# A change to a kernel

A Trainium2 kernel in Tile. Each change is traced through the code before it is run; then its result is given, and at the end why.

## The inputs

From the reference program:

~~~python
D_MODEL = 1024
BATCH = 1
SEQ = 256
DEPTH = 1
MEM_LEN = 256
SSM_WIDTH = 512
SSM_GROUP = 16
SSM_GROUPS = SSM_WIDTH // SSM_GROUP
SSM_STATE = 64
DSA_HEADS = 8
DSA_HEAD_DIM = 64
IDX_HEADS = 4
IDX_DIM = 64
IDX_TOPK_MAX = 256
Q_BLOCK = 128
MEM_HEADS = 4
MEM_HEAD_DIM = 128
N_BRANCHES = 3
ROPE_THETA = 10000.0
N_GROUPS = 4
EXPERTS_PER_GROUP = 8
N_EXPERTS = N_GROUPS * EXPERTS_PER_GROUP
TOP_K_EXPERTS = 2
EXPERT_FF = 512
EPS = 1e-6
IN_SPLITS = (SSM_WIDTH, DSA_HEADS * DSA_HEAD_DIM, DSA_HEAD_DIM, DSA_HEAD_DIM, IDX_HEADS * IDX_DIM, IDX_DIM, IDX_HEADS, MEM_HEADS * MEM_HEAD_DIM, N_BRANCHES * D_MODEL)
IN_COLS = sum(IN_SPLITS)
kernel_name = 'hybrid_s5_dsa_memxattn_hmoe'
F32 = jnp.float32
~~~

The reference program's inputs, by name, type and shape:

~~~text
x: float32 [1, 256, 1024]
mem: float32 [1, 256, 1024]
positions: int32 [1, 256]
g_mix: float32 [1, 1024]
g_mem: float32 [1, 1024]
w_in: float32 [1, 1024, 5060]
lam_re: float32 [1, 32, 64]
lam_im: float32 [1, 32, 64]
log_dt: float32 [1, 32]
b_re: float32 [1, 32, 64, 16]
b_im: float32 [1, 32, 64, 16]
c_re: float32 [1, 32, 16, 64]
c_im: float32 [1, 32, 16, 64]
d_skip: float32 [1, 512]
w_glu: float32 [1, 512, 512]
g_q: float32 [1, 64]
g_k: float32 [1, 64]
g_qm: float32 [1, 128]
g_km: float32 [1, 128]
w_mem_kv: float32 [1, 1024, 1024]
w_up_ssm: float32 [1, 512, 1024]
w_up_dsa: float32 [1, 512, 1024]
w_up_mem: float32 [1, 512, 1024]
w_out: float32 [1, 1024, 1024]
g_ffn: float32 [1, 1024]
w_group: float32 [1, 1024, 4]
b_group: float32 [1, 4]
w_expert: float32 [1, 1024, 32]
b_expert: float32 [1, 4, 8]
w_gate: float32 [1, 32, 1024, 512]
w_up: float32 [1, 32, 1024, 512]
w_down: float32 [1, 32, 512, 1024]
~~~

## The kernel

This version passes the check below. Parts that the changes do not touch are left out, as marked.

~~~python
from contextlib import ExitStack
import numpy as np
import concourse.bass as bass
import concourse.tile as tile
from concourse import mybir
from concourse._compat import with_exitstack
F32 = mybir.dt.float32
F32R = mybir.dt.float32r
BF16 = mybir.dt.bfloat16
I32 = mybir.dt.int32
I16 = mybir.dt.int16
U16 = mybir.dt.uint16
AF = mybir.ActivationFunctionType
ALU = mybir.AluOpType
AX = mybir.AxisListType
PSUM = bass.MemoryType.PSUM
D = 1024
T = 256
EPS = 1e-6
NE = 32
FF = 512
CAP = 32
TWO_PI = 6.283185307179586
PI_LO = 3.1415925
MAGIC = 12582912.0
CW1 = 6.28125
CW2 = float((np.array([TWO_PI - CW1], np.float32).view(np.uint32) & np.uint32(0xFFFFF000)).view(np.float32)[0])
CW3 = TWO_PI - CW1 - CW2
NEG = -3.0e38
MARK = -3.4e38
THR = -3.35e38
MS = 128.0 ** -0.5
SLOT = 2048
PAR = dict(b=[4.4], pm=4, a0=0.0, s0=0.0, m0=5.0, warm=12, warm2=5, warm3=[3, 1])
NSLOT = 25
GEN = (1, 2, 3, 4, 5, 6, 10, 11, 12, 13, 18, 24)
FIXED = [s for s in range(NSLOT) if s not in GEN]
def _offsets(widths):
    off, o = {}, 0
    for k, w in widths.items():
        off[k] = (o, o + w)
        o += w
    return off, o
_EARLY = dict(halfpi=1, mask4=4, dskip=4, lre=16, lim=16, ldt=16, inv=32, iota=256, ident=128, gq=64,
              gk=64, gqm=128, gkm=128)
_LATE = dict(gffn=8, gff=8, bias=36, wr=288, tri=128, ones=128)
E_OFF, E_END = _offsets(_EARLY)
L_OFF, L_END = _offsets(_LATE)
MISC = 7 * 256 - E_END - 16
@with_exitstack
def hybrid_kernel(ctx: ExitStack, tc: tile.TileContext, A: dict, out: bass.AP, dbg=None):
    nc = tc.nc
    dbg = dbg or {}
    V, G, S, PE, SP = nc.vector, nc.gpsimd, nc.scalar, nc.tensor, nc.sync
    def dump(name, ap):
        if name in dbg:
            SP.dma_start(dbg[name], ap)
    def dump_sum(name, hi, lo):
        if name in dbg:
            t = sl(23, 0, 1024, b=4, t=T)
            V.tensor_tensor(t, hi, lo, ALU.add)
            SP.dma_start(dbg[name], t)
    pool = ctx.enter_context(tc.tile_pool(name="pool", bufs=1))
    arena = pool.tile([128, len(FIXED), SLOT], F32, name="arena")
    cur = {}
    def new(s, dt=F32):
        if s in GEN:
            cur[s] = pool.tile([128, SLOT], dt, tag=f"s{s}", name=f"s{s}")
    early = pool.tile([128, E_END], F32, name="early")
    g8 = pool.tile([128, 2, 8], F32, name="g8")
    misc = pool.tile([128, MISC], F32, name="misc")
    used = [0]
    def mi(*shape):
        n = int(np.prod(shape))
        v = misc[:, used[0]:used[0] + n]
        used[0] += n
        assert used[0] <= MISC, used[0]
        return v if len(shape) == 1 else v.rearrange("p (a b) -> p a b", a=shape[0])
    def sl(s, off, n, /, **dims):
        v = (cur[s] if s in GEN else arena[:, FIXED.index(s)])[:, off:off + n]
        if dims:
            names = list(dims)
            v = v.rearrange("p (" + " ".join(names) + ") -> p " + " ".join(names), **{k: dims[k] for k in names[:-1]})
        return v
    def ec(k):
        return early[:, E_OFF[k][0]:E_OFF[k][1]]
    ident, iota, halfpi = ec("ident"), ec("iota"), ec("halfpi")
    pp = ExitStack()
    PJ = pp.enter_context(tc.tile_pool(name="PJ", bufs=3, space=PSUM))
    TP = pp.enter_context(tc.tile_pool(name="TP", bufs=1, space=PSUM))
    AT = pp.enter_context(tc.tile_pool(name="AT", bufs=4, space=PSUM))
    def pj():
        return PJ.tile([128, 512], F32, tag="pj", name="pj")
    def tp():
        return TP.tile([128, 512], F32, tag="tp", name="tp")
    def at():
        return AT.tile([128, 512], F32, tag="at", name="at")
    x_tok = sl(0, 0, 2048, t=2, d=D)
    for s_ in (1, 2, 3, 4):
        new(s_, F32R)
# ... lines 101 to 103 left out
    mT = [sl(s, 0, 2048, k=8, t=T) for s in (3, 4)]
    xT_raw, mT_raw = sl(5, 0, 2048, k=8, t=T), sl(6, 0, 2048, k=8, t=T)
    RAW, SPL = (7, 8, 9), (10, 11, 12)
    places = {"gd": 5, "gm": 3, "gs": 4, "yd": 6, "ym": 13, "ys": 24, "ysp": 18}
    made = {}
    def gate(n):
        if "g" + n not in made:
            new(places["g" + n])
            made["g" + n] = sl(places["g" + n], 0, 2048, t=2, d=D)
        return made["g" + n]
    def pair_of(n):
        if n not in made:
            new(places[n], F32R)
            made[n] = [sl(places[n], 1024 * i, 1024, k=4, t=T) for i in range(2)]
        return made[n]
    toks = [sl(*at_, 1024, t=2, c=512) for at_ in ((0, 0), (0, 1024), (13, 1024))]
    qT, qiT = sl(14, 0, 1024, k=4, t=T), sl(14, 1024, 512, k=2, t=T)
    kbd = sl(14, 1536, 512)
    a_tok, kibd, sneg = sl(15, 0, 904, t=2, c=452), sl(15, 904, 512), sl(15, 1416, 512, t=2, s=T)
    kmT, qmT = sl(16, 0, 1024, k=4, t=T), sl(16, 1024, 1024, k=4, t=T)
    vm, uT = sl(17, 0, 1024, t=2, c=512), sl(17, 1024, 1024, k=4, t=T)
    lC, lAB = sl(18, 0, 1024).rearrange("p (g k h) -> p g k h", g=16, k=2), \
        sl(18, 1024, 1024).rearrange("p (q w s) -> p q w s", q=4, w=2)
    mem_tok = sl(22, 0, 2048, t=2, d=D)
    sms = [sl(22, 1024 * i, 1024, h=4, s=T) for i in range(2)]
    PTs = [sl(23, 1024 * i, 1024).rearrange("p (k h q) -> p k h q", k=2, h=4) for i in range(2)]
    caus, cneg = sl(24, 0, 512, t=2, s=T), sl(24, 512, 512, t=2, s=T)
    Zp = [sl(24, 1024 + 512 * i, 512).rearrange("p (g r h) -> p g r h", g=16, r=2) for i in range(2)]
    SP.dma_start(g8, A["g8"])
    SP.dma_start(xT_raw[:, 0:4], A["xT"][:, 0:4])
    warm = sl(24, 0, 512).bitcast(BF16)
    G.memset(warm, 0.0)
    wps = at()
    for _ in range(PAR["warm"]):
        PE.matmul(wps, lhsT=warm[:, 0:128], rhs=warm[:, 0:512], start=True, stop=True)
    jobs = []
    quarters = []
    halves_q = []
    def job(name, lhs, srcs, w, evac):
        j = dict(name=name, lhs=lhs, srcs=srcs, w=w, evac=evac, kts=4 * len(srcs), w2={}, ps=None, done=False)
        jobs.append(j)
        for i in range(2 * len(srcs)):
            if i % 2 == 0:
                halves_q.append((j, i // 2))
            quarters.append((j, i, len(halves_q) - 1))
        return j
    nload = [0]
    def load_half(n):
        while nload[0] <= n and nload[0] < len(halves_q):
            j, i = halves_q[nload[0]]
            dst = sl(RAW[nload[0] % 3], 0, 4 * j["w"], k=4, w=j["w"])
            if nload[0] == 0:
                for k in range(0, 4, 2):
                    SP.dma_start(dst[:, k:k + 2], j["srcs"][i][:, k:k + 2])
            else:
                SP.dma_start(dst, j["srcs"][i])
            nload[0] += 1
    def split(q):
        if q >= len(quarters):
            return
        j, i, hc = quarters[q]
        load_half(hc)
        w = j["w"]
        src = sl(RAW[hc % 3], 2 * w * (i % 2), 2 * w)
        new(SPL[q % 3], F32R)
        hi, lo = (sl(SPL[q % 3], 1024 * n, 2 * w) for n in range(2))
        j["w2"][i] = [v.rearrange("p (k w) -> p k w", k=2) for v in (hi, lo)]
        S.copy(hi, src)
        (G if q % PAR['pm'] == PAR['pm'] - 1 else V).tensor_tensor(lo, src, hi, ALU.subtract)
        if i % 2 == 1:
            load_half(hc + 3)
    def product(q):
        j, i, _ = quarters[q]
        if j["ps"] is None:
            j["ps"] = [pj() for _ in range(2)]
        w = j["w"]
        hi, lo = j["w2"][i]
        lhs = j["lhs"]() if callable(j["lhs"]) else j["lhs"]
        last = 2 * i + 2 == j["kts"]
        for k, tt in [(k, tt) for tt in range(2) for k in range(2)] if last else \
                [(k, tt) for k in range(2) for tt in range(2)]:
                kt = 2 * i + k
                ps = j["ps"][tt][:, :w]
                lh, ll = (lhs[n][:, kt, tt * 128:tt * 128 + 128] for n in range(2))
                PE.matmul(ps, lhsT=lh, rhs=hi[:, k], start=kt == 0, stop=False)
                PE.matmul(ps, lhsT=lh, rhs=lo[:, k], start=False, stop=False)
                PE.matmul(ps, lhsT=ll, rhs=hi[:, k], start=False, stop=kt == j["kts"] - 1)
        if 2 * i + 2 == j["kts"]:
            for tt in range(2):
                j["evac"](tt, j["ps"][tt][:, :w])
            j["ps"] = None
            j["done"] = True
    rx, rm, rxh = mi(2), mi(2), mi(2)
    def scaled(dst, r):
        def ev(tt, ps):
            S.activation(dst[:, tt, :], ps, AF.Copy, scale=r[:, tt:tt + 1])
        return ev
    def gated(n, nh):
        def ev(tt, ps):
            S.activation(gate(n)[:, tt, 512 * nh:512 * nh + 512], ps, AF.Tanh, scale=rxh[:, tt:tt + 1])
        return ev
    def halves(ap):
        return [ap[:, 0:4, :], ap[:, 4:8, :]]
# ... lines 207 to 209 left out
    def merge(n, nh, first):
        def ev(tt, ps):
            gt = gate(n)[:, tt, 512 * nh:512 * nh + 512]
            m = mg[:, tt, 512 * nh:512 * nh + 512]
            if first:
                V.scalar_tensor_tensor(m, gt, 1.0, ps, ALU.add, ALU.mult)
            else:
                V.scalar_tensor_tensor(gt, gt, 1.0, ps, ALU.add, ALU.mult)
                (V if n == "s" else G).tensor_tensor(m, m, gt, ALU.add)
        return ev
    def glu_ev(tt, ps):
        S.activation(tg[:, tt, :], ps, AF.Tanh, scale=0.5)
    def out_ev(nh):
        def ev(tt, ps):
            xs = x_tok[:, tt, 512 * nh:512 * nh + 512]
            V.scalar_tensor_tensor(xs, ps, 0.5, xs, ALU.mult, ALU.add)
        return ev
    Ju = job("u", hT, halves(A["w_u"]), 512, scaled(toks[0], rx))
    Ja = job("a", hT, halves(A["w_a"]), 452, scaled(a_tok, rx))
    Jq = job("q", hT, halves(A["w_q"]), 512, scaled(toks[1], rx))
    Jkm = job("km", mT, halves(A["w_km"]), 512, scaled(toks[0], rm))
    Jvm = job("vm", mT, halves(A["w_vm"]), 512, scaled(vm, rm))
    Jqm = job("qm", hT, halves(A["w_qm"]), 512, scaled(toks[2], rx))
    def gates(n, b):
        return [job("g" + n, hT, halves(A["w_g"][2 * b + nh]), 512, gated(n, nh)) for nh in range(2)]
    def ups(n, b):
        return [job(n, lambda: pair_of("y" + n), [A["w_upb"][b, nh]], 512, merge(n, nh, n == "d")) for nh in range(2)]
    Jgd, Jgm = gates("d", 1), gates("m", 2)
    Jgs = gates("s", 0)
    Jd, Jm = ups("d", 1), ups("m", 2)
    Jglu = job("glu", lambda: pair_of("ysp"), [A["w_glu"]], 512, glu_ev)
    Js = ups("s", 0)
    Jo = [job("o", mgT, halves(A["w_o"][nh]), 512, out_ev(nh)) for nh in range(2)]
    load_half(0)
    SP.dma_start(xT_raw[:, 4:8], A["xT"][:, 4:8])
    load_half(1)
    SP.dma_start(early, A["early"])
    SP.dma_start(x_tok, A["x"].rearrange("(t p) d -> p t d", p=128))
    posr, posc = sl(23, 256, 256).bitcast(I32), sl(23, 512, 2).bitcast(I32)
    SP.dma_start(sl(21, 0, 1024), A["ssm_bc"])
    load_half(2)
    SP.dma_start(posr, A["pos_row"])
    SP.dma_start(posc, A["pos_col"])
    bre, bim, cre, cim = (sl(21, 256 * i, 256, g=16, h=16) for i in range(4))
    SP.dma_start(mT_raw, A["memT"])
    SP.dma_start(mem_tok, A["mem"].rearrange("(t p) d -> p t d", p=128))
    def split_T(dst, raw, g):
        for k in range(8):
            yield 0.4
            S.activation(dst[0][:, k], raw[:, k], AF.Copy, scale=g[:, k:k + 1])
            V.scalar_tensor_tensor(dst[1][:, k], raw[:, k], g[:, k:k + 1], dst[0][:, k], ALU.mult, ALU.subtract)
    junk = sl(23, 1536, 512).bitcast(BF16)
    def sumsq(dst, src):
        for tt in range(2):
            S.activation(junk, src[:, tt, :], AF.Square, accum_out=dst[:, tt:tt + 1])
    def inv_sqrt(v, n):
        V.tensor_scalar(v, v, 1.0 / n, EPS, ALU.mult, ALU.add)
        S.activation(v, v, AF.Sqrt)
        V.reciprocal(v, v)
    for n_, _ in enumerate(split_T(hT, xT_raw, g8[:, 0])):
        if n_ in (1, 3):
            split(n_ // 2)
    sumsq(rx, x_tok)
    inv_sqrt(rx, D)
    V.tensor_scalar_mul(rxh, rx, 0.5)
    def reduce_angle(a, k):
        V.tensor_scalar(k, a, 1.0 / TWO_PI, MAGIC, ALU.mult, ALU.add)
        V.tensor_scalar(k, k, MAGIC, None, ALU.subtract)
        for c in (CW1, CW2, CW3):
            V.scalar_tensor_tensor(a, k, -c, a, ALU.mult, ALU.add)
        V.tensor_scalar(a, a, PI_LO, -PI_LO, ALU.min, ALU.max)
    turn, rdec = mi(16), mi(16)
    def ssm_params():
        sc = [sl(23, 520 + 16 * i, 16) for i in range(12)]
        lre, lim = ec("lre"), ec("lim")
        dt, are, th, thk, sth, cth, ar, ai, nn, t1, cr, ci = sc
        S.activation(dt, ec("ldt"), AF.Exp)
        V.tensor_tensor(are, lre, dt, ALU.mult)
        V.tensor_tensor(th, lim, dt, ALU.mult)
        S.activation(rdec, are, AF.Exp)
        reduce_angle(th, thk)
        S.activation(sth, th, AF.Sin)
        S.activation(thk, th, AF.Abs)
        S.activation(cth, thk, AF.Sin, scale=-1.0, bias=halfpi)
        V.tensor_scalar_mul(turn, th, 1.0 / TWO_PI)
        yield 1.0
        V.tensor_tensor(ar, rdec, cth, ALU.mult)
        V.tensor_scalar(ar, ar, 1.0, None, ALU.subtract)
        V.tensor_tensor(ai, rdec, sth, ALU.mult)
        V.tensor_tensor(nn, lre, lre, ALU.mult)
        V.tensor_tensor(t1, lim, lim, ALU.mult)
        V.tensor_tensor(nn, nn, t1, ALU.add)
        V.reciprocal(nn, nn)
        V.tensor_tensor(cr, lre, ar, ALU.mult)
        V.tensor_tensor(t1, lim, ai, ALU.mult)
# ... lines 305 to 317 left out
        for w, (x1, x2, op) in enumerate(((bre, bim, ALU.subtract), (bim, bre, ALU.add))):
            V.tensor_tensor(t2, x1, crb, ALU.mult)
            V.tensor_tensor(t3, x2, cib, ALU.mult)
            for o in range(2):
                h = slice(64 * o, 64 * o + 64)
                V.tensor_tensor(Zp[w][h, :, o, :], t2[h], t3[h], op)
        for o in range(2):
            h = slice(64 * o, 64 * o + 64)
            V.tensor_copy(lC[h, :, 0, 16 * o:16 * o + 16], cre[h])
            V.tensor_scalar_mul(lC[h, :, 1, 16 * o:16 * o + 16], cim[h], -1.0)
        yield 2.4
    pc_f = mi(2)
    rope_t = {}
    for n_, nm in enumerate("qki"):
# ... lines 332 to 334 left out
        def parts(src, n, o):
            r = src.bitcast(U16).rearrange("p (n two) -> p n two", two=2)
            s = src.bitcast(I16).rearrange("p (n two) -> p n two", two=2)
            lo, hi = sl(13, o, n), sl(13, o + n, n)
            V.tensor_copy(lo, r[:, :, 0])
            V.tensor_copy(hi, s[:, :, 1])
            return lo, hi
# ... lines 342 to 357 left out
        S.activation(cos_t, angk, AF.Sin, scale=-1.0, bias=halfpi)
# ... lines 359 to 374 left out
    def rope(dst, src, tab, tt, nh, tmp):
        C, Sn = tab[0][:, tt, :], tab[1][:, tt, :]
        t = tmp.rearrange("p (h d) -> p h d", d=64)[:, :nh, :]
        Sb = [Sn[:, 32 * i:32 * i + 32].unsqueeze(1).to_broadcast([128, nh, 32]) for i in range(2)]
        V.tensor_tensor(t[:, :, 0:32], src[:, :, 32:64], Sb[0], ALU.mult)
        V.tensor_tensor(t[:, :, 32:64], src[:, :, 0:32], Sb[1], ALU.mult)
        V.tensor_tensor(dst, src, C.unsqueeze(1).to_broadcast([128, nh, 64]), ALU.mult)
        V.tensor_tensor(dst, dst, t, ALU.add)
    hst = mi(16)
    def head_rms(src, nh, dh, sq, slot, gb=None):
        sq = sq.rearrange("p (h d) -> p h d", d=dh)[:, :nh, :]
        st = hst[:, 8 * slot:8 * slot + nh]
        S.activation(sq, src, AF.Square)
        V.tensor_reduce(st, sq, AX.X, ALU.add)
        inv_sqrt(st, dh)
        V.tensor_tensor(src, src, st.unsqueeze(2).to_broadcast([128, nh, dh]), ALU.mult)
        if gb is not None:
            G.tensor_tensor(src, src, gb.unsqueeze(1).to_broadcast([128, nh, dh]), ALU.mult)
    def cols(tt):
        return slice(tt * 128, tt * 128 + 128)
    def transposed(src, n, ps=None):
        ps = tp() if ps is None else ps
        for j in range(n):
            PE.transpose(ps[:, 128 * j:128 * j + 128], src[:, 128 * j:128 * j + 128], ident)
        return ps
# ... lines 400 to 402 left out
    def tables(hb):
        b = hbuf[hb % 2]
        m, k = b["v"]
        for j in range(2):
            g = 2 * hb + j
            G.tensor_scalar(k[:, j], iota, turn[:, g:g + 1], MAGIC, ALU.mult, ALU.add)
            G.tensor_scalar_mul(m[:, j], iota, turn[:, g:g + 1])
        G.tensor_scalar(k, k, 1.0, -MAGIC, ALU.mult, ALU.add)
        G.tensor_tensor(m, m, k, ALU.subtract)
        S.activation(b["st"], m, AF.Sin, scale=6.283185)
        S.activation(b["ct"], m, AF.Abs)
        S.activation(b["ct"], b["ct"], AF.Sin, scale=-6.283185, bias=halfpi)
    def ssm():
# ... lines 416 to 421 left out
        yield 0.1
        yps = None
        for hb in range(8):
            b = hbuf[hb % 2]
            blk, rp = hb // 2, hb % 2
            if rp == 0:
# ... lines 428 to 431 left out
                for q in range(4):
                    S.activation(lAB[:, q].rearrange("p w s -> p (w s)"), ps[:, 0:256], AF.Copy,
                                 scale=ec("mask4")[:, q:q + 1])
                yield 0.1
            RE, IM = at(), at()
            for w, ps in ((0, RE), (1, IM)):
                for j in range(2):
                    PE.matmul(ps[:, 256 * j:256 * j + 256], lhsT=lAB[:, 2 * rp + j, w, :], rhs=uT[:, blk, :],
                              start=True, stop=True)
            RE, IM = (p.rearrange("p (j t) -> p j t", j=2) for p in (RE, IM))
            ct, st, v, z = b["ct"], b["st"], b["v"], b["z"]
# ... lines 443 to 479 left out
        yield 1.2
        yield Jglu
        for tt in range(2):
            ps = transposed(tg[:, tt, :], 4).rearrange("p (b t) -> p b t", b=4)
            u = uT[:, :, cols(tt)]
            V.scalar_tensor_tensor(u, ps, 1.0, u, ALU.add, ALU.mult)
            hi, lo = (v[:, :, cols(tt)] for v in pair_of("ys"))
            S.activation(hi, u, AF.Copy, scale=0.5)
            V.scalar_tensor_tensor(lo, u, 0.5, hi, ALU.mult, ALU.subtract)
        dump_sum("ysT", *pair_of("ys"))
        yield 2.4
    mx, ssum = mi(16), mi(16)
    nmx_n = [0]
    def softmax(sm, m, scale):
        s4 = ssum[:, 4 * (nmx_n[0] % 4):4 * (nmx_n[0] % 4) + 4]
        nmx_n[0] += 1
        V.tensor_scalar_mul(m, m, -scale)
        for j in range(4):
            S.activation(sm[:, j, :], sm[:, j, :], AF.Exp, bias=m[:, j:j + 1], scale=scale, accum_out=s4[:, j:j + 1])
        V.reciprocal(s4, s4)
        for j in range(4):
            (G if j % 2 else V).tensor_scalar_mul(sm[:, j, :], sm[:, j, :], s4[:, j:j + 1])
    def p_transposed(sm, PT):
        for kt in range(2):
            ps = tp()
            for j in range(4):
                PE.transpose(ps[:, 128 * j:128 * j + 128], sm[:, j, kt * 128:kt * 128 + 128], ident)
            S.copy(PT[:, kt], ps.rearrange("p (b t) -> p b t", b=4))
    def y_split(n, h, c, ps):
        hi, lo = (v[:, h, c] for v in pair_of("y" + n))
        S.copy(hi, ps)
        V.tensor_tensor(lo, ps, hi, ALU.subtract)
    def attention():
        yield from positions()
        G.memset(kbd, 0.0)
        G.memset(kibd, 0.0)
        yield Ja
        for tt in range(2):
            c = cols(tt)
            qk = sl(22, 512 * tt, 512, h=8, d=64)
            tmp = sl(22, 1024, 512)
            rope(qk[:, 0:5, :], a_tok[:, tt, 128:448].rearrange("p (h d) -> p h d", h=5), rope_t["i"], tt, 5, tmp)
            G.tensor_copy(qk[:, 5, :], qk[:, 4, :])
# ... lines 523 to 530 left out
            for o in range(2):
                h = slice(64 * o, 64 * o + 64)
                S.copy(kibd[h, 256 * o + 128 * tt:256 * o + 128 * tt + 128], ps[h, 256:384])
                S.copy(kbd[h, 256 * o + 128 * tt:256 * o + 128 * tt + 128], ps[h, 384:512])
            yield 0.4
        iscs = []
        for tt in range(2):
            r = sms[tt]
            for hp in range(2):
                ps = at()
                PE.matmul(ps, lhsT=qiT[:, hp, cols(tt)], rhs=kibd, start=True, stop=True)
                S.activation(r[:, 2 * hp:2 * hp + 2, :].rearrange("p h s -> p (h s)"), ps, AF.Relu)
            wi = hst[:, 8 * tt:8 * tt + 4]
# ... lines 544 to 576 left out
        for tt in range(2):
            for h4 in range(2):
                sm, PT = sms[h4], PTs[h4]
                m = mx[:, 8 + 4 * h4:12 + 4 * h4]
                for i in range(2):
                    ps = at()
                    PE.matmul(ps, lhsT=qT[:, 2 * h4 + i, cols(tt)], rhs=kbd, start=True, stop=True)
                    for o in range(2):
                        V.tensor_tensor_reduce(sm[:, 2 * i + o, :], ps[:, 256 * o:256 * o + 256], sneg[:, tt, :], 1.0,
                                               MARK, ALU.add, ALU.max, m[:, 2 * i + o:2 * i + o + 1])
                    yield 0.7
                softmax(sm, m, 0.125)
                yield 0.5
                p_transposed(sm, PT)
                yield 0.1
                ps = at().rearrange("p (h t) -> p h t", h=4)[:, 0:2]
                for i in range(2):
                    for o in range(2):
                        for kt in range(2):
                            PE.matmul(ps[64 * o:64 * o + 64, i, :], lhsT=v_tok[:, kt, :], rhs=PT[:, kt, 2 * i + o, :],
                                      start=kt == 0, stop=kt == 1)
                y_split("d", slice(2 * h4, 2 * h4 + 2), cols(tt), ps)
                yield 0.4
        dump_sum("ydT", *pair_of("yd"))
# ... lines 601 to 609 left out
        PT = sl(23, 0, 2048).rearrange("p (k h q) -> p k h q", k=2, h=4)
        for tt in range(2):
            sm, m = sms[tt], mx[:, 8 + 4 * tt:12 + 4 * tt]
            for h2 in range(2):
                ps = at()
                for i in range(2):
                    PE.matmul(ps[:, 256 * i:256 * i + 256], lhsT=qmT[:, 2 * h2 + i, cols(tt)], rhs=kmT[:, 2 * h2 + i, :],
                              start=True, stop=True)
                pv = ps.rearrange("p (h s) -> p h s", h=2)
                V.tensor_reduce(m[:, 2 * h2:2 * h2 + 2], pv, AX.X, ALU.max)
                S.copy(sm[:, 2 * h2:2 * h2 + 2, :], pv)
                yield 0.6
            softmax(sm, m, MS)
            yield 0.5
            p_transposed(sm, PT[:, :, :, cols(tt)])
            yield 0.1
        for h2 in range(2):
            ps = at().rearrange("p (h t) -> p h t", h=2)
            for i in range(2):
                h = 2 * h2 + i
                for kt in range(2):
                    PE.matmul(ps[:, i, :], lhsT=vm[:, kt, 128 * h:128 * h + 128], rhs=PT[:, kt, h, :], start=kt == 0,
                              stop=kt == 1)
            y_split("m", slice(2 * h2, 2 * h2 + 2), slice(0, T), ps)
            yield 0.6
        dump_sum("ymT", *pair_of("ym"))
    def memory():
        sumsq(rm, mem_tok)
        inv_sqrt(rm, D)
        yield from split_T(mT, mT_raw, g8[:, 1])
    def merged_T(nh):
        if not mgT:
            for s_ in (5, 6):
                new(s_, F32R)
                mgT.append(sl(s_, 0, 2048, k=8, t=T))
        for tt in range(2):
            ps = transposed(mg[:, tt, 512 * nh:512 * nh + 512], 4).rearrange("p (b t) -> p b t", b=4)
            o = [mgT[n][:, 4 * nh:4 * nh + 4, cols(tt)] for n in range(2)]
            S.copy(o[0], ps)
            V.tensor_tensor(o[1], ps, o[0], ALU.subtract)
    gens = [[attention(), PAR['a0'], None], [ssm(), PAR['s0'], None], [memory(), PAR['m0'], None]]
    def advance(budget):
        while budget > 0:
            ready = [g for g in gens if g[2] is None or g[2]["done"]]
            if not ready:
                return
            g = min(ready, key=lambda g: g[1])
            try:
                r = next(g[0])
            except StopIteration:
                gens.remove(g)
                continue
            if isinstance(r, dict):
                g[2] = r
            else:
                g[1] += r
                g[2] = None
                budget -= r
    def drain(gen_done):
        while any(g[0] is gen_done for g in gens):
            n = len(gens)
            advance(0.1)
            if len(gens) == n and all(g[2] is not None and not g[2]["done"] for g in gens):
                return
    nq = len(quarters)
    RING = (15, 23, 1, 2, 13, 3, 19, 20, 21, 18, 4, 24, RAW[nq // 2 % 3], 16, RAW[(nq // 2 + 1) % 3],
            RAW[(nq // 2 + 2) % 3]) + tuple(SPL[(nq + i) % 3] for i in range(3)) + (5, 6)
    def chunks(src, by_columns=False):
        g, u = (src(n).rearrange("(p k) f -> p k f", k=8) for n in ("w_gate", "w_up"))
        d = src("w_down").rearrange("(h b p) d -> p h b d", h=2, b=2)
        dc = src("w_down").rearrange("(f p) d -> p f d", p=128)
        return [v[:, 4 * i:4 * i + 4, :] for i in range(2) for v in (g, u)] + \
            ([dc[:, :, 512 * i:512 * i + 512] for i in range(2)] if by_columns else [d[:, i] for i in range(2)])
    allc = [c for e in range(NE) for c in chunks(lambda n: A[n][e], e == NE - 1)]
    fed = [0]
    chunk_at = {}
    def place(n):
        s = RING[n % len(RING)]
        new(s)
        chunk_at[n] = sl(s, 0, SLOT)
        return chunk_at[n]
    def feed(upto):
        while fed[0] < min(upto, len(allc)):
            c = allc[fed[0]]
            dst = place(fed[0]).rearrange("p (k w) -> p k w", k=c.shape[1])
            SP.dma_start(dst, c)
            fed[0] += 1
    late = sl(14, 0, L_END)
    def lc(k):
        return late[:, L_OFF[k][0]:L_OFF[k][1]]
    att, stt, mmt = (g[0] for g in gens)
    x_back = [False]
    def finish(gen):
        while True:
            g = next((g for g in gens if g[0] is gen), None)
            if g is None or (g[2] is not None and not g[2]["done"]):
                return
            try:
                r = next(gen)
            except StopIteration:
                gens.remove(g)
                return
            g[2] = r if isinstance(r, dict) else None
    x2T = sl(22, 0, 2048, k=8, t=T)
    def x2_T(nh):
        for tt in range(2):
            ps = transposed(x_tok[:, tt, 512 * nh:512 * nh + 512], 4, at()).rearrange("p (b t) -> p b t", b=4)
            (S.copy if tt else V.tensor_copy)(x2T[:, 4 * nh:4 * nh + 4, cols(tt)], ps)
    ssq4 = mi(4)
    def x2_half(nh):
        x2_T(nh)
        for tt in range(2):
            S.activation(sl(17, 0, 512), x_tok[:, tt, 512 * nh:512 * nh + 512], AF.Square,
                         accum_out=ssq4[:, 2 * nh + tt:2 * nh + tt + 1])
    def logits(nh):
        for tt in range(2):
            for kt in range(4 * nh, 4 * nh + 4):
                PE.matmul(lps[tt], lhsT=x2T[:, kt, cols(tt)], rhs=wr[:, kt, :], start=kt == 0, stop=kt == 7)
    for q in range(len(quarters)):
        j, i, _ = quarters[q]
        if j is Jkm and i == 0:
            finish(mmt)
        if j is Jd[0] and i == 0:
            finish(att)
            SP.dma_start(x_tok, A["x"].rearrange("(t p) d -> p t d", p=128))
            SP.dma_start(late, A["late"])
            wr = lc("wr").rearrange("p (k w) -> p k w", k=8)
            tri, ones = (lc(n_).bitcast(BF16)[:, 0:128] for n_ in ("tri", "ones"))
            for n_, v in (("tri", tri), ("ones", ones)):
                t_ = sl(14, 1216, 128)
                G.tensor_copy(t_, lc(n_))
                G.tensor_copy(v, t_)
            G.tensor_tensor(wr, wr, lc("gffn").unsqueeze(2).to_broadcast([128, 8, 36]), ALU.mult)
        if j is Jglu and i == 0 or j is Js[0] and i == 0:
            finish(stt)
        if j is Jo[0] and i == 2:
            merged_T(1)
            feed(14)
        split(q + 2)
        product(q)
        if gens:
            advance(PAR['b'][min(q // 8, len(PAR['b']) - 1)] - (0 if q % PAR['pm'] == PAR['pm'] - 1 else 1.13))
        if j is Js[1] and i == 0:
            merged_T(0)
        if j is Jo[1] and i == 1:
            x2_half(0)
        if j is Jo[1] and i == 2:
            lps = [at()[:, 0:36] for _ in range(2)]
            logits(0)
            S.activation(rx[:, 0:1], ssq4[:, 1:2], AF.Sqrt)
        for jj, n in ((Jd[1], 4), (Jglu, 9), (Js[0], 10), (Jo[0], 12)):
            if j is jj and i == 0:
                feed(n)
        for before, n in ((7, 13), (5, 15), (3, 17), (2, 18), (1, 19)):
            if q == nq - before:
                feed(n)
    feed(21)
    dump("x2", x_tok)
    rto = [600]
    def rt(*shape):
        n = 2 * int(np.prod(shape, initial=1))
        v = sl(14, rto[0], n)
        rto[0] += n
        assert rto[0] <= 1152
        if not shape:
            return v
        names = ["t", "a", "b"][:1 + len(shape)]
        return v.rearrange("p (" + " ".join(names) + ") -> p " + " ".join(names), t=2,
                           **({"a": shape[0]} if len(shape) > 1 else {}))
    r2, lgp, lst, mk = rt(), rt(16), rt(8), rt(16)
    elr, lst2, mke = rt(32), rt(8), rt(32)
# ... lines 781 to 783 left out
    logits(1)
    V.tensor_tensor(r2, ssq4[:, 0:2], ssq4[:, 2:4], ALU.add)
    inv_sqrt(r2, D)
    for tt in range(2):
        V.scalar_tensor_tensor(lgp[:, tt, 0:4], lps[tt][:, 0:4], r2[:, tt:tt + 1], lc("bias")[:, 0:4], ALU.mult, ALU.add)
        V.scalar_tensor_tensor(elr[:, tt], lps[tt][:, 4:36], r2[:, tt:tt + 1], lc("bias")[:, 4:36], ALU.mult, ALU.add)
    def b_(t, n):
        return t.unsqueeze(2).to_broadcast([128, t.shape[1], n])
    wps = at()
    for _ in range(PAR["warm2"]):
        PE.matmul(wps[0:16, 0:256], lhsT=lgp[:, 0, :], rhs=iota, start=True, stop=True)
    gl, el = lgp[:, :, 0:4], elr.rearrange("p t (g e) -> p t g e", g=4)
    pen, top = rt(4), rt(8)
    V.tensor_reduce(lst[:, :, 0], gl, AX.X, ALU.max)
    for tt in range(2):
        V.match_replace(out=mk[:, tt, :], in_to_replace=lst[:, tt, :], in_values=lgp[:, tt, :], imm_value=MARK)
# ... lines 800 to 802 left out
        V.max(out=top[:, tt, :], in_=elr[:, tt, :])
    V.tensor_copy(lst2[:, :, 0:2], top[:, :, 0:2])
    for tt in range(2):
        V.match_replace(out=mke[:, tt, :], in_to_replace=lst2[:, tt, :], in_values=elr[:, tt, :], imm_value=MARK)
    cw, slot = rt(32), rt(32)
    asg = sl(14, 1152, 32).bitcast(BF16).rearrange("p (t e) -> p t e", t=2)
    V.tensor_scalar(asg, mke, THR, None, ALU.is_le)
    pps = tp()[:, 0:64].rearrange("p (t e) -> p t e", t=2)
    PE.matmul(pps[:, 0, :], lhsT=tri, rhs=asg[:, 0, :], start=True, stop=True)
    PE.matmul(pps[:, 1, :], lhsT=ones, rhs=asg[:, 0, :], start=True, stop=False)
    PE.matmul(pps[:, 1, :], lhsT=tri, rhs=asg[:, 1, :], start=False, stop=True)
    V.tensor_scalar(slot, asg, 1.0, -1000.0, ALU.subtract, ALU.mult)
    V.tensor_tensor(slot, slot, pps, ALU.add)
    dump("slot", slot)
    def weights_of_tokens():
# ... lines 818 to 825 left out
        V.tensor_tensor(esum, esum, gsum, ALU.mult)
        V.reciprocal(esum, esum)
        V.tensor_tensor(cw, cw, b_(esum, 32), ALU.mult)
        dump("cw", cw)
    both = sl(14, 1184, 16).bitcast(BF16)
    V.tensor_tensor(both, asg[:, 0, :], asg[:, 1, :], ALU.add)
    cps = at()[0:1, 0:32]
    PE.matmul(cps, lhsT=ones[:, 0:1], rhs=both, start=True, stop=True)
    cmax, nro = mi(1)[0:1], mi(1)[0:1].bitcast(I32)
    V.tensor_reduce(cmax, cps, AX.X, ALU.max)
    V.tensor_scalar(cmax, cmax, 1.0 / CAP, -0.5 / CAP - 0.5, ALU.mult, ALU.add)
# ... lines 837 to 840 left out
    ACC = ctx.enter_context(tc.tile_pool(name="ACC", bufs=1, space=PSUM))
    W4 = ctx.enter_context(tc.tile_pool(name="W4", bufs=4, space=PSUM))
    acc = [[ACC.tile([128, 512], F32, tag=f"acc{tt}{nh}", name=f"acc{tt}{nh}") for nh in range(2)] for tt in range(2)]
    gff = mi(8)
    V.tensor_copy(gff, lc("gff"))
    def w4():
        return W4.tile([128, 512], F32, tag="w4", name="w4")
    Dm, Cm = (sl(14, 1216 + 256 * i, 256).rearrange("p (t e s) -> p t e s", t=2, e=4) for i in range(2))
    Df, Cf = (v.rearrange("p t e s -> p t (e s)") for v in (Dm, Cm))
    Y = sl(22, 0, 1024)
    def one_hot(dst, col, fac):
        for tt in range(2):
            G.tensor_scalar(dst[:, tt, :], iota[:, 0:CAP], col[:, tt:tt + 1], fac[:, tt:tt + 1], ALU.is_equal, ALU.mult)
    def turned(n):
        ps = w4()[:, 0:256].rearrange("p (t q) -> p t q", t=2)
        for tt in range(2):
            PE.transpose(ps[:, tt, :], Cf[:, tt, :], ident)
        CT = sl(14, 256 * n, 256, t=2, q=128)
        V.tensor_copy(CT, ps)
        return CT
    def combine(CT, y, n, nh, start=False, stop=False):
        for tt in range(2):
            PE.matmul(acc[tt][nh], lhsT=CT[0:n, tt, :], rhs=y[0:n], start=start, stop=stop)
    def group(n, e0, weights, done, first=False, last=False, extra=False):
# ... lines 865 to 867 left out
        def weights_of(j):
            if j not in wts:
                wts[j] = weights(j)
            return wts[j]
        def dispatch(half):
            xg = w4().rearrange("p (k s) -> p k s", k=4)
            for k in range(4):
                for tt in range(2):
                    PE.matmul(xg[:, k, :], lhsT=x_tok[:, tt, 4 * half + k::8], rhs=Df[:, tt, :], start=tt == 0,
                              stop=tt == 1)
            for k in range(0, 4, 2):
                h = slice(4 * half + k, 4 * half + k + 2)
                V.tensor_tensor(xe[:, h], xg[:, k:k + 2], b_(gff[:, h], 128), ALU.mult)
        def gate_up(j, gu, half):
            wt = weights_of(j)
            for kt in range(4 * half, 4 * half + 4):
                for q in range(4):
                    w = wt[2 * (kt // 4) + q // 2].rearrange("p (k w) -> p k w", k=4)
                    PE.matmul(gu[32 * q:32 * q + 32, :], lhsT=xe[:, kt, 32 * j:32 * j + 32],
                              rhs=w[:, kt % 4, 256 * (q % 2):256 * (q % 2) + 256], start=kt == 0, stop=kt == 7,
                              tile_position=(0, 32 * q))
            done(j, 2 * half + 2)
        ib = iota[:, 0:CAP].unsqueeze(1).unsqueeze(1).to_broadcast([128, 2, 4, CAP])
        V.tensor_tensor(Dm, ib, slot[:, :, e0:e0 + 4].unsqueeze(3).to_broadcast([128, 2, 4, CAP]), ALU.is_equal)
# ... lines 892 to 901 left out
        CT = turned(b)
        if last:
            V.tensor_copy(Cm[:, :, 0:3], Cm[:, :, 3:4].to_broadcast([128, 2, 3, CAP]))
            CTL = turned(1 - b)
        for j in range(4):
            jb = j % 2
            wt = weights_of(j)
            if j == 0:
                gu = gu0
            else:
                gu = w4()[:, 0:256]
                for half in range(2):
                    gate_up(j, gu, half)
                    if last and j == 3 and half == 0:
                        for nh in range(2):
                            a = slice(512 * nh, 512 * nh + 512)
                            combine(CT, Y[:, a], 96, nh)
                    if last and j == 3:
                        wps = w4()
                        for _ in range(PAR["warm3"][half]):
                            PE.matmul(wps, lhsT=ident, rhs=wt[2 * half + 1][:, 0:512], start=True, stop=True)
            sg, hid = sl(22, 1024 + 256 * jb, 256), sl(22, 1536 + 256 * jb, 256)[0:64]
            S.activation(sg[64:128, :], gu[0:64, :], AF.Silu)
# ... lines 925 to 927 left out
                PE.transpose(htp[:, k, :], hid[:, 128 * k:128 * k + 128], ident[0:64, 0:64])
            hd = sl(14, 1728 + 128 * jb, 128, b=2, s=64)
            V.tensor_copy(hd, htp)
            if last and j == 2:
                for nh in range(2):
                    a = slice(512 * nh, 512 * nh + 512)
                    for tt in range(2):
                        PE.matmul(acc[tt][nh], lhsT=ident, rhs=x_tok[:, tt, a], start=False, stop=False)
            if last and j == 3:
                ys = []
                for c in range(2):
                    wc = wt[4 + c].rearrange("p (f d) -> p f d", f=4)
                    ys.append(sl(17, 1024 * (1 - b) + 512 * c, 512))
                    for i in range(2):
                        dn = w4()[:, 0:256]
                        for f in range(4):
                            h, kb = f // 2, f % 2
                            PE.matmul(dn[32 * f:32 * f + 32, :], lhsT=hd[:, kb, 32 * h:32 * h + 32],
                                      rhs=wc[:, f, 256 * i:256 * i + 256], start=True, stop=True,
                                      tile_position=(0, 32 * f))
                        (S.copy if i else V.tensor_copy)(ys[c][:, 256 * i:256 * i + 256], dn)
                for c in range(2):
                    a = slice(512 * c, 512 * c + 512)
                    combine(CTL, ys[c], 128, c, stop=True)
                for c in range(2):
                    a = slice(512 * c, 512 * c + 512)
                    for tt in range(2):
                        (S.copy if tt else V.tensor_copy)(res[:, tt, a], acc[tt][c])
                        (nc.scalar if tt else SP).dma_start(out[128 * tt:128 * tt + 128, a], res[:, tt, a])
                return
            dn = w4()[:, 0:256]
            for c in range(2):
                w = wt[4 + c].rearrange("p (b d) -> p b d", b=2)
                for kb in range(2):
                    for q in range(4):
                        PE.matmul(dn[32 * q:32 * q + 32, :], lhsT=hd[:, kb, 32 * c:32 * c + 32],
                                  rhs=w[:, kb, 256 * q:256 * q + 256], start=c + kb == 0, stop=c + kb == 2,
                                  tile_position=(0, 32 * q))
                done(j, 5 + c)
            for q in range(4):
                (S.copy if q % 2 else V.tensor_copy)(Y[32 * j:32 * j + 32, 256 * q:256 * q + 256],
                                                     dn[32 * q:32 * q + 32, :])
        for nh in range(2):
            a = slice(512 * nh, 512 * nh + 512)
            combine(CT, Y[:, a], 128, nh, start=first or extra, stop=extra)
        if extra:
# ... lines 974 to 977 left out
    def late_weights(e0, j):
        ws = []
        for i, c in enumerate(chunks(lambda n: A[n][bass.ds(e0 + j, 1)].rearrange("o a b -> (o a) b"))):
            s_ = SPARE[i]
            new(s_)
            ws.append(sl(s_, 0, SLOT))
            SP.dma_start(ws[-1].rearrange("p (k w) -> p k w", k=c.shape[1]), c)
        return ws
    for g in range(8):
        if g == 7:
            SPARE = [RING[n % len(RING)] for n in range(len(allc) - len(RING), len(allc) - len(RING) + 7)]
# ... lines 989 to 994 left out
    with tc.For_i(0, rounds, 1):
        with tc.For_i(0, NE, 4) as e0:
            rot = sl(14, 512, 72).rearrange("p (t e) -> p t e", t=2)
            for k, t in enumerate((slot, cw)):
                V.tensor_copy(rot[:, :, 0:32], t)
                V.tensor_scalar(rot[:, :, 32:36], t[:, :, 0:4], -float(CAP) if k == 0 else 0.0, None, ALU.add)
                V.tensor_copy(t, rot[:, :, 4:36])
            group(0, 28, lambda j: late_weights(e0, j), lambda j, i: None, extra=True)
        SP.dma_start(out.rearrange("(t p) d -> p t d", p=128), res)
def layout(**i):
    i = {k: np.asarray(v) for k, v in i.items()}
    w = i["w_in"][0]
    def rows8(m):
        return np.ascontiguousarray(m.reshape(128, 8, -1))
    def tiles(m):
        return np.ascontiguousarray(m.reshape(-1, 128, m.shape[1]).transpose(1, 0, 2))
    def rep(v):
        return np.broadcast_to(v.reshape(1, -1), (128, v.size))
    def pairs(m):
        m = m.reshape(16, 2, *m.shape[1:])
        return np.moveaxis(m, 0, 2).reshape(128, 16, *m.shape[3:])
    p = np.arange(128)
    f = np.float32
    s = {
        "halfpi": np.full((128, 1), np.pi / 2, f), "mask4": (p[:, None] // 32 == np.arange(4)).astype(f),
        "dskip": i["d_skip"][0].reshape(4, 128).T, "lre": pairs(i["lam_re"][0]), "lim": pairs(i["lam_im"][0]),
        "ldt": pairs(np.repeat(i["log_dt"][0][:, None], 64, 1)),
        "inv": rep(f(1.0) / (f(10000.0) ** (np.arange(0, 64, 2, dtype=f) / f(64)))), "iota": rep(np.arange(256, dtype=f)),
        "ident": np.eye(128, dtype=f), "gq": rep(i["g_q"][0]), "gk": rep(i["g_k"][0]), "gqm": rep(i["g_qm"][0]),
# ... lines 1024 to 1048 left out
def kernel(**inputs):
    import concourse.bacc as bacc
    from concourse.bass_utils import run_bass_kernel_spmd
    arrays = layout(**inputs)
    nc = bacc.Bacc("TRN2", target_bir_lowering=False, num_devices=1)
    aps = {n: nc.dram_tensor(n, a.shape, mybir.dt.from_np(a.dtype), kind="ExternalInput").ap()
           for n, a in arrays.items()}
    out = nc.dram_tensor("out_0_dram", (T, D), F32, kind="ExternalOutput").ap()
    with tile.TileContext(nc, schedule_with_timeline_sim=True) as tc:
        hybrid_kernel(tc, aps, out)
    r = run_bass_kernel_spmd(nc, [arrays], core_ids=[0])
    return np.asarray(r.results[0]["out_0_dram"]).reshape(1, T, D)
~~~

## The check

Each version is built for the chip and then run in the instruction-level simulator with its race detector on. The run must end, and the outputs must be finite and agree with the reference within bounds. A version can fail by a data race, a semaphore race, a deadlock, NaN or inf, wrong values, a read of memory that it has not written, or a refusal by the build. The simulator fills memory that was never written with NaN and refuses most reads of bytes that still belong to an earlier tile. Tile gives a tile its slot at its first write; tiles of one tag take their slots in the order in which the code first writes them, while other ready work may be reordered; a deadlock over slots is found when the kernel is built.

## Change 1, to the kernel above

~~~diff
--- before.py
+++ after.py
@@ -31,7 +31,7 @@
 THR = -3.35e38
 MS = 128.0 ** -0.5
 SLOT = 2048
-PAR = dict(b=[4.4], pm=4, a0=0.0, s0=0.0, m0=5.0, warm=12, warm2=5, warm3=[3, 1])
+PAR = dict(b=[4.8], pm=4, ml=3, a0=0.0, s0=0.0, m0=5.0, warm=9, warm2=5, warm3=[3, 1])
 NSLOT = 25
 GEN = (1, 2, 3, 4, 5, 6, 10, 11, 12, 13, 18, 24)
 FIXED = [s for s in range(NSLOT) if s not in GEN]
@@ -130,9 +130,10 @@
     caus, cneg = sl(24, 0, 512, t=2, s=T), sl(24, 512, 512, t=2, s=T)
     Zp = [sl(24, 1024 + 512 * i, 512).rearrange("p (g r h) -> p g r h", g=16, r=2) for i in range(2)]
     SP.dma_start(g8, A["g8"])
-    SP.dma_start(xT_raw[:, 0:4], A["xT"][:, 0:4])
+    SP.dma_start(xT_raw[:, 0:2], A["xT"][:, 0:2])
     warm = sl(24, 0, 512).bitcast(BF16)
     G.memset(warm, 0.0)
+    S.activation(warm[:, 512:513], warm[:, 0:1], AF.Copy, scale=1.0)
     wps = at()
     for _ in range(PAR["warm"]):
         PE.matmul(wps, lhsT=warm[:, 0:128], rhs=warm[:, 0:512], start=True, stop=True)
@@ -155,6 +156,8 @@
             if nload[0] == 0:
                 for k in range(0, 4, 2):
                     SP.dma_start(dst[:, k:k + 2], j["srcs"][i][:, k:k + 2])
+                    if k == 0:
+                        SP.dma_start(xT_raw[:, 2:4], A["xT"][:, 2:4])
             else:
                 SP.dma_start(dst, j["srcs"][i])
             nload[0] += 1
@@ -244,15 +247,16 @@
     SP.dma_start(xT_raw[:, 4:8], A["xT"][:, 4:8])
     load_half(1)
     SP.dma_start(early, A["early"])
+    load_half(2)
     SP.dma_start(x_tok, A["x"].rearrange("(t p) d -> p t d", p=128))
     posr, posc = sl(23, 256, 256).bitcast(I32), sl(23, 512, 2).bitcast(I32)
-    SP.dma_start(sl(21, 0, 1024), A["ssm_bc"])
-    load_half(2)
     SP.dma_start(posr, A["pos_row"])
     SP.dma_start(posc, A["pos_col"])
+    SP.dma_start(sl(21, 0, 1024), A["ssm_bc"])
     bre, bim, cre, cim = (sl(21, 256 * i, 256, g=16, h=16) for i in range(4))
-    SP.dma_start(mT_raw, A["memT"])
-    SP.dma_start(mem_tok, A["mem"].rearrange("(t p) d -> p t d", p=128))
+    def load_memory():
+        SP.dma_start(mT_raw, A["memT"])
+        SP.dma_start(mem_tok, A["mem"].rearrange("(t p) d -> p t d", p=128))
     def split_T(dst, raw, g):
         for k in range(8):
             yield 0.4
@@ -746,6 +750,8 @@
             merged_T(1)
             feed(14)
         split(q + 2)
+        if q == PAR["ml"]:
+            load_memory()
         product(q)
         if gens:
             advance(PAR['b'][min(q // 8, len(PAR['b']) - 1)] - (0 if q % PAR['pm'] == PAR['pm'] - 1 else 1.13))
@@ -946,8 +952,6 @@
                                       rhs=wc[:, f, 256 * i:256 * i + 256], start=True, stop=True,
                                       tile_position=(0, 32 * f))
                         (S.copy if i else V.tensor_copy)(ys[c][:, 256 * i:256 * i + 256], dn)
-                for c in range(2):
-                    a = slice(512 * c, 512 * c + 512)
                     combine(CTL, ys[c], 128, c, stop=True)
                 for c in range(2):
                     a = slice(512 * c, 512 * c + 512)
~~~

### Trace

1. The hunks, in order.
 - `PAR`: `b` goes from 4.4 to 4.8, `warm` from 12 to 9, and `ml=3` is new. This affects the interleaving budget and the warm-up matmuls on one `at` bank.
 - The first load of `xT_raw` (slot 5) shrinks from k-tiles 0:4 to 0:2.
 - New ScalarE copy of `warm[:, 0:1]` into `warm[:, 512:513]` (slot 24).
 - `load_half` issues `xT_raw[:, 2:4]` between the two pieces of half 0.
 - `load_half(2)` moves before the `x_tok` load, and `ssm_bc` (slot 21) moves after the position loads.
 - The loads of `mT_raw` (slot 6) and `mem_tok` (slot 22) become `load_memory()`, called at `q == 3`.
 - In the last expert, `combine(CTL, ys[c], ...)` moves into the loop that makes `ys[c]`. It touches banks `acc[tt][c]` and slot 17.

2. Is all of `xT_raw` still written before it is read? The pieces are 0:2 after `g8`, 2:4 inside the explicit `load_half(0)` when `k == 0`, and 4:8 after it. `nload[0] == 0` holds only on that call, so 2:4 is issued once. The first reader is `split_T(hT, xT_raw, g8[:, 0])`, later in the code. 0:2, 2:4 and 4:8 cover all eight k-tiles. The closure name `xT_raw` is bound before `load_half` is defined. Closed.

3. Is the new ScalarE operation legal? `warm` is 512 fp32 columns viewed as 1024 bf16, so index 512 is inside it. `G.memset(warm, 0.0)` writes all of it first, so column 0 is initialised. Input and output are SBUF, and the copy with a scale is a form used in `scaled`. The warm matmuls read columns 0:512, and the write goes to column 512, so the ranges are disjoint. Later users of slot 24 (`caus`, `cneg`) come after in program order and the dependency tracking sees the same tile. No NaN and no ordering gap.

4. Does `warm=9` leave anything unset? The loop writes one `at()` tile with `start=True, stop=True` each time, and that `wps` is never read. Nine trips instead of twelve change only time.

5. Does `load_half(2)` stay in ring order? Job u has two sources, so halves 0 and 1 belong to u and half 2 is the first half of job a, with width 452. They land in `RAW[0]`, `RAW[1]`, `RAW[2]`, slots 7, 8, 9. The counter reaches 3. In the `split_T(hT...)` loop, `split(0)` and `split(1)` run. The second has `i = 1` and calls `load_half(3)`, which reuses slot 7 after both reads of half 0 have been traced. Middle trip: `split(5)` has `hc = 2` and requests half 5 into slot 9, after quarters 4 and 5 read it. The move shifts a DMA by a few places and keeps this order.

6. Moved `ssm_bc` and position loads: slot 21 is read as `bre`, `bim`, `cre`, `cim` in `ssm_params`, and `posr`/`posc` in `positions`. Generator bodies run only from `advance` or `finish` in the main loop, after all these loads are traced. `x_tok` is loaded before `sumsq(rx, x_tok)`. Closed by the position of the main loop.

7. Last expert: `combine` for c = 0 now follows the two evacuations of `ys[0]`, columns 0:256 and 256:512, so all 512 columns exist. For c = 1 the same holds. `ys[0]` and `ys[1]` are different halves of the 1024-column region. `CTL` is defined because `last` is true. The accumulations go to `acc[0][c]` and `acc[1][c]` with start False. Do the `dn` matmuls for c = 1, which use `start=True`, clear bits of `acc`? They go to `w4` tiles, which are other banks. The Trainium skill's page on PSUM says the zero region of a first matmul is only the bank holding its output, so the open `acc` groups keep their bits. The evacuations into `res` remain after both combines. The variable `a` removed from the first loop is set again in the next one.

8. Can the memory generator run before `load_memory()`? Its first step is `sumsq(rm, mem_tok)`, up to the first `yield 0.4`. Previously the loads preceded every `advance`. Now quarters 0, 1 and 2 each call `advance(4.8 - 1.13 = 3.67)` before the load is traced. At q = 3 the load comes after `split(5)` and before `product(3)` and its `advance`. So the danger lies in three calls, at least 11.01 units of consumption in total.

9. `advance` takes the ready generator with the smallest clock. Memory starts at 5.0, the others at 0.0. Memory is chosen when each other generator is either blocked or past 5.0. Attention blocks at `yield Ja`; Ja is quarters 4 to 7, so it cannot be released before q = 7. If the SSM generator waits on Ju (quarters 0 to 3), it is released only by `product(3)`. The printed SSM yields before the hidden lines are 1.0 and 2.4, so 3.4 plus whatever lines 305 to 317 hold.

10. Taking only the printed 3.4 for SSM, attention would get about 7.6 of the 11.01. If the yields of `positions()` passed 5.0 in small steps, or ended early at `Ja`, memory would be picked within quarter 2 and would read unwritten slot 22. If the hidden yields are large, or the SSM chain is longer before blocking, memory waits until q = 3. The yields of `positions`, lines 305 to 317 and lines 416 to 421 are left out, so this cannot be settled. It stays an open risk of an unwritten read, not a shown fault.

11. Is the late load clear of other users of slots 22 and 6? Attention writes `qk` in slot 22 only after Ja, quarter 7 or later, which follows the load at q = 3. Memory's `sumsq` must precede that write in the code. From q = 3 to q = 6 attention is blocked if it has reached Ja, and the budget is 4.8 and then 3 times 3.67, shared by SSM and memory. Memory needs only one turn once SSM's clock passes 5.0. For slot 6, `yd` is taken at the first `y_split("d", ...)`, well after Ja and the score stages. `finish(mmt)` at q = 12, the first quarter of Jkm, bounds the last read of `mT_raw`. A larger `b` gives generators more turns per quarter and does not remove any gate by a job.

12. Is `mT` ready for Jkm? `finish(mmt)` runs before `product(12)`, and the load at q = 3 precedes it. Closed.

13. Weighing: the DMA splits, the warm-up copy and the moved combine all close on printed lines. The riskiest new access is the first read of `mem_tok`, guarded by `m0=5.0` and `if q == PAR["ml"]: load_memory()`, which stands before the q = 3 `advance`. No printed line shows memory taking a turn in quarters 0 to 2, though the printed costs leave a narrow margin. The forecast is a pass, with an unwritten read as the chief alternative.

Verdict before the run: it passes the check (chance of passing: 66 in 100).

### Result

The version read memory that it had not written, or went out of bounds.

~~~text
RuntimeError: Attempt to read data for sbuf tensor s6_76 (id: 15) accessed memory that's uninitialized
~~~

## Trying a fix

The message reports an unwritten read of tile `s6_76`; 15 is its id. Slot 6 holds `mT_raw`, which `split_T(mT, mT_raw, g8[:, 1])` reads inside `memory()`. Change 1 traces its only load at q == 3, but `advance` already runs in quarters 0 to 2. There `m0=5.0` is only a clock: `ready` drops a blocked generator, so with attention waiting on `Ja` and the SSM likely on `Ju`, memory is the only choice whatever its clock. Step 10 left this open and named slot 22; `sumsq(rm, mem_tok)` has the same early read. One repair is to hold the generator itself until both loads are traced. The third field of its `gens` entry does that and keeps the late load; a larger `m0` would not.

~~~diff
--- before.py
+++ after.py
@@ -255,4 +255,5 @@
     SP.dma_start(sl(21, 0, 1024), A["ssm_bc"])
     bre, bim, cre, cim = (sl(21, 256 * i, 256, g=16, h=16) for i in range(4))
+    mem_in = dict(done=False)
     def load_memory():
         SP.dma_start(mT_raw, A["memT"])
@@ -652,5 +653,5 @@
             S.copy(o[0], ps)
             V.tensor_tensor(o[1], ps, o[0], ALU.subtract)
-    gens = [[attention(), PAR['a0'], None], [ssm(), PAR['s0'], None], [memory(), PAR['m0'], None]]
+    gens = [[attention(), PAR['a0'], None], [ssm(), PAR['s0'], None], [memory(), PAR['m0'], mem_in]]
     def advance(budget):
         while budget > 0:
@@ -753,4 +754,5 @@
         if q == PAR["ml"]:
             load_memory()
+            mem_in["done"] = True
         product(q)
         if gens:
~~~

Neither `advance` nor `finish` can now step memory before both loads are traced. The new risk is that memory runs too late, after attention reuses slots 22 and 6. Quarters 3 to 6 grant 4.8 + 3 * 3.67 = 15.81; taking the SSM from 0 to 8.2 and memory through its 3.2 costs about 11.4 plus a small overshoot, so memory should end before `Ja` is done. Left-out uses of slots 22 and 23 stay the main doubt. Chance of passing: 85 in 100.

The patched version passed the check.

The run confirms that holding memory until the loads are traced cures the fault; the patched version was not run on a chip. The late load stays, and memory loses only turns it could not use. "with attention waiting on `Ja`" is a guess at the left-out yields of `positions()`; the forecast's count and the claim that a larger `m0` would not help rest on it too. Memory also gets in when each other generator is either blocked or past 5.0. The printed lines show no second place to mend.

## Why change 1 failed

Dependencies follow the order of the code: a read traced before the load that should feed it does not wait for that load. `advance` ranks the generators that are ready, and only the third field of an entry can hold one back. In the earlier passing kernel the loads stood before any `advance`, so no wait was needed.

A chip would be harmed too, by the code's order: `mT` would be made from whatever slot 6 held (not run).

The trace in hindsight. Steps 8 to 10 found the hazard: three `advance` calls before the load, and `memory()` chosen as soon as the others are blocked or past 5.0. Step 13 then called the first read "guarded by `m0=5.0`", though step 9 had shown that this number only ranks the ready generators.

Step 10 named the early pick but did not add the two clocks. Two clocks of 5.0 absorb 10.0, less than the 11.01 granted. A generator blocked below 5.0, as attention at `yield Ja` may be, absorbs less still. Memory stays out only if attention and SSM overshoot 5.0 by enough to use up the rest. That makes early entry the likelier case from printed numbers, with no wait to forbid it.

Step 10 also named only slot 22 as the unwritten read; the first early turn stops at `yield 0.4`, but a second one before q = 3 reads `mT_raw` in slot 6. Step 11 tested the late load against other users of slots 22 and 6, but not against the generator's own earlier turn. Step 12 closed too soon for the same reason: `finish(mmt)` after the load does not redo a read of `mT_raw` traced before it. The patched version supplies the missing wait.

To carry over. When a load moves from before a loop of interleaved generators to a given trip of it, check that the generator reading those bytes cannot reach the read before that trip's load. A starting clock is only a priority, so compare the budget of the earlier trips with what the other generators can absorb.
